# A change to a kernel

A Trainium2 kernel in raw Bass. Each change is traced through the code before it is run; then its result is given, and at the end why.

## The inputs

From the reference program:

~~~python
D_MODEL = 1024
BATCH = 1
SEQ = 256
DEPTH = 1
SSD_HEADS = 16
SSD_HEAD_DIM = 64
SSD_INNER = SSD_HEADS * SSD_HEAD_DIM
SSD_GROUPS = 2
SSD_STATE = 128
SSD_CONV = 4
SSD_CHUNK = 128
CONV_CH = SSD_INNER + 2 * SSD_GROUPS * SSD_STATE
SB_HEADS = 8
SB_HEAD_DIM = 64
SB_INNER = SB_HEADS * SB_HEAD_DIM
SB_BLOCK = 128
N_BRANCH = 2
MEM_LEN = 256
XA_HEADS = 4
XA_HEAD_DIM = 128
XA_INNER = XA_HEADS * XA_HEAD_DIM
N_EXPERTS = 32
TOP_K = 4
D_FF = D_MODEL
SWIGLU_LIMIT = 7.0
SWIGLU_ALPHA = 1.702
MOE_BLOCK = 256
EPS = 1e-6
SPLIT_Z = SSD_INNER
SPLIT_XBC = SPLIT_Z + CONV_CH
SPLIT_DT = SPLIT_XBC + SSD_HEADS
SPLIT_Q = SPLIT_DT + SB_INNER
SPLIT_K = SPLIT_Q + SB_INNER
SPLIT_V = SPLIT_K + SB_INNER
N_IN = SPLIT_V + N_BRANCH * D_MODEL
kernel_name = "hybrid_ssd_stickbreak_moe_block"
~~~

The reference program's inputs, by name, type and shape:

~~~text
x: float32 [1, 256, 1024]
mem: float32 [1, 256, 1024]
g_mix: float32 [1, 1024]
w_in: float32 [1, 1024, 6160]
conv_w: float32 [1, 4, 1536]
conv_b: float32 [1, 1536]
dt_bias: float32 [1, 16]
a_log: float32 [1, 16]
d_skip: float32 [1, 16]
g_ssd: float32 [1, 1024]
w_ssd_out: float32 [1, 1024, 1024]
w_sb_out: float32 [1, 512, 1024]
w_out: float32 [1, 1024, 1024]
g_xattn: float32 [1, 1024]
g_mem: float32 [1, 1024]
w_xq: float32 [1, 1024, 512]
w_xkv: float32 [1, 1024, 1024]
w_xo: float32 [1, 512, 1024]
g_moe: float32 [1, 1024]
w_router: float32 [1, 1024, 32]
b_router: float32 [1, 32]
w_gu: float32 [1, 32, 1024, 2048]
b_gu: float32 [1, 32, 2048]
w_down: float32 [1, 32, 1024, 1024]
b_down: float32 [1, 32, 1024]
g_final: float32 [1024]
~~~

## The kernel

This version passes the check below. Parts that the changes do not touch are left out, as marked.

~~~python
from contextlib import ExitStack
import numpy as np
import concourse.bass as bass
from concourse import mybir
F32 = mybir.dt.float32
F32R = mybir.dt.float32r
BF16 = mybir.dt.bfloat16
U32 = mybir.dt.uint32
I32 = mybir.dt.int32
ALU = mybir.AluOpType
ACT = mybir.ActivationFunctionType
AX = mybir.AxisListType
P = 128
D = 1024
T = 256
TB = T // P
KD = D // P
# ... lines 18 to 20 left out
NCB = (D + 2 * GRP * NST) // P
# ... lines 22 to 24 left out
NE, TOPK, FF = 32, 4, 1024
LIM, ALPHA = 7.0, 1.702
COL_Z, COL_XBC = 0, D
# ... lines 28 to 34 left out
SW = 512
SLOTS = 64
GE = 4
# ... lines 38 to 42 left out
PAIRS = 10
OLD_PAIRS = 8
GU_PR = KD // 2
EXP_PR = GU_PR + FF // P // 4
def stripes():
    s = [("xbc", "w_in", COL_XBC + SW * i, KD, "channel", "act") for i in range(3)]
    s += [("q", "w_in", COL_Q, KD, "channel", "dve"), ("k", "w_in", COL_K, KD, "channel", "dve"),
          ("v", "w_in", COL_V, KD, "token", "act")]
    s += [("z", "w_in", COL_Z + SW * i, KD, "token", "act") for i in range(2)]
    s += [("gate", "w_in", COL_G + SW * i, KD, "token", "act") for i in range(4)]
    for i in range(2):
        s += [("ssd_out", "w_ssd_out", SW * i, KD, "token", "dve"),
              ("sb_out", "w_sb_out", SW * i, SB_IN // P, "token", "dve")]
    s += [("xk", "w_xkv", 0, KD, "channel", "act")]
    s += [("out", "w_out", SW * i, KD, "token", "dve") for i in range(2)]
    s += [("xv", "w_xkv", H_XA * DX, KD, "token", "act")]
    s += [("xq", "w_xq", 0, KD, "channel", "act")]
    s += [("xo", "w_xo", SW * i, H_XA * DX // P, "token", "dve") for i in range(2)]
# ... lines 61 to 65 left out
CHUNKS = [(n, c) for n, st in enumerate(STRIPES) for c in range(st[3] // 4)]
# ... lines 67 to 69 left out
FRONT_CH = len(CHUNKS)
# ... lines 71 to 74 left out
    before = EMPTIED[:EMPTIED.index(n) + 1]
# ... lines 76 to 82 left out
LAST_RAW = FRONT_CH - RING_SPLIT
# ... lines 84 to 89 left out
def lo_tile(m, k):
    if m == 0:
        return ("dve", k + 1) if k < LO_HALF else ("pool", k - LO_HALF + 1)
    if m < LO_DVE:
        return "dve", KT * m - LO_HALF + k + 1
    return "pool", LO_HALF + KT * (m - LO_DVE) + k + 1
def lo_counts(m):
    return dict(lo_tile(m, k) for k in range(KT))
def lo_count(m):
    return lo_tile(m, KT - 1)
def hi_count(m, k):
    return k + 1 if m == 0 else KT + m
def halves_pair(m):
    return (HALF_SLOT + 2 * (m % SPLIT)) // 2
QUADS = 5
RING_QUADS = RING // 4
KV_QUAD, SPARE_QUAD = RING_QUADS, RING_QUADS + 1
QUAD_ORDER = [KV_QUAD, 0, 1, 2, SPARE_QUAD]
STEP_PR = BODY * EXP_PR
assert (LAST_RAW % RING_SPLIT, RING_SPLIT, X_SLOT) == (2, 5, 5)
assert STEP_PR % OLD_PAIRS == 0
assert PAIRS == 2 * QUADS and halves_pair(FRONT_CH - 3) == 3 and halves_pair(FRONT_CH - 1) == 5
DN_PR = EXP_PR - GU_PR
MAIN_PR = NE * EXP_PR
def gu_at(n, c):
    return c if n == 0 else n * EXP_PR - DN_PR + c
def dn_at(n, c):
    return (n + 1) * EXP_PR - DN_PR + GU_PR + c if n < NE - 1 else MAIN_PR - DN_PR + c
ONCE = PAIRS
# ... lines 119 to 125 stand in the diff
SHIFTED = 2 * HALVED
LAST_WHOLE = MAIN_PR // 2 - 11
def home(m):
    return (m - (ONCE < m < SHIFTED)) % PAIRS
def whole(quad):
    return HALVED <= quad <= LAST_WHOLE
def pair_sem(m):
    return home(m) - home(m) % 2 if whole(m // 2) else home(m)
def pair_filled(m):
    if m == ONCE:
        return 16
    return 16 * sum(i != ONCE and pair_sem(i) == pair_sem(m) and not (whole(i // 2) and i % 2)
                    for i in range(m + 1 if not whole(m // 2) else m - m % 2 + 1))
def last_user(m):
    return max(i for i in range(m - m % 2 if whole(m // 2) else m)
               if i != ONCE and (home(i) == home(m) or whole(m // 2) and home(i) // 2 == home(m) // 2))
TR_X, TR_Y, TR_MEM, TR_MERGED, TR_H1, TR_H2 = range(6)
NORMED = [0, 2, 4]
WARM = (14, 4)
XLO = {TR_MERGED: (2, 4)}
K_BANK = (5, 7, 4, 6)
H2_BANKS = (4, 5)
SQUARED = {"x": 1, "y": 5, "mem": 7, "h1": 8, "h2a": 9, "h2b": 10, "final0": 11, "final1": 12}
ROW_MIX, ROW_XATTN, ROW_MEM, ROW_SSD = 0, KD, 2 * KD, 3 * KD
ROW_CW = 4 * KD
ROW_CB = ROW_CW + CONV * NCB
ROW_FIN = ROW_CB + NCB
ROWS = ROW_FIN + KD
def build(nc, x_rows, columns, mem_rows, chunks, w_step, dt_bias, a_log, d_skip, g_moe, w_router, b_router,
          w_gu, b_gu, w_down, b_down, out):
    ctx = ExitStack()
    with ctx:
        def sb(name, shape, dt=F32):
            return ctx.enter_context(nc.sbuf_tensor(name, shape, dt))
# ... lines 160 to 167 left out
        h = sb("h", [P, TB, D])
# ... lines 169 to 184 left out
        aligned_of["xs"] = aligned()
        xs = sb("xs", [P, TB, D])
# ... lines 187 to 191 left out
        gates = sb("gates", [P, TB, 2 * D])
        xn_at = aligned()
        xn = sb("xn", [P, TB, D])
        kv_quad = nc.alloc_sbuf_tensor_at("kv_quad", [P, 4, CH], F32, offset=kv_at)
        aligned_of["scr"] = aligned()
        scr = sb("scr", [P, 4, 512])
        aligned_of["junk"] = aligned()
        junk_t = sb("junk", [P, 2 * TB * TABW])
        pcol = sb("pcol", [P, ROWS])
        ident = sb("ident", [P, P])
        ones = sb("ones", [P, P])
        u_strict = sb("u_strict", [P, P])
        front_tri = sb("front_tri", [P, 4, P])
        nones, u_incl, l_strict, nl_incl = (front_tri[:, i, :] for i in range(4))
        identx = sb("identx", [P, TABW])
        iota_s = sb("iota_s", [P, SLOTS])
        iota_e = sb("iota_e", [P, NE])
        wr = sb("wr", [P, KD, NE])
        gmoe = sb("gmoe", [P, KD])
        head_rows = sb("head_rows", [P, 3, H_SSD])
        brt = sb("brt", [P, NE])
        ss = sb("ss", [P, 16])
        mhalf = sb("mhalf", [P, 4])
        eps = sb("eps", [P, 1])
        lg = sb("lg", [P, TB, NE])
        top8 = sb("top8", [P, TB, 8])
        idx8 = sb("idx8", [P, TB, 8], U32)
        idxf = sb("idxf", [P, TB, TOPK])
        g4 = sb("g4", [P, TB, TOPK])
        rsm = sb("rsm", [P, 8])
        xas = sb("xas", [P, 3, 2 * H_XA])
        mask = sb("mask", [P, TB, NE], BF16)
# ... lines 224 to 230 stand in the diff
        w_dt_hi, w_dt_lo = (nc.alloc_sbuf_tensor_at(f"w_dt_{part}", [P, KD, H_SSD], F32R,
                                                    offset=aligned_of["qT"] + i * KD * H_SSD * 4)
                            for i, part in enumerate(("hi", "lo")))
        mem_lo = nc.alloc_sbuf_tensor_at("mem_lo", [P, KD, T], F32R, offset=aligned_of["xs"])
        mem_hi = nc.alloc_sbuf_tensor_at("mem_hi", [P, KD, T], F32R, offset=kv_at)
        sb_hi = nc.alloc_sbuf_tensor_at("sb_hi", [P, SB_IN // P, T], F32R, offset=aligned_of["qT"])
        sb_lo = nc.alloc_sbuf_tensor_at("sb_lo", [P, SB_IN // P, T], F32R, offset=aligned_of["scr"])
        o_hi, o_lo = (nc.alloc_sbuf_tensor_at(f"o_{name}", [P, H_XA, T], F32R,
                                              offset=aligned_of["scr"] + i * H_XA * T * 4)
                      for i, name in enumerate(("hi", "lo")))
        kT = kv[:, 0:D].rearrange("p (c t) -> p c t", t=T)
        v = kv[:, D:].rearrange("p (b d) -> p b d", b=TB)
        scr2 = small[:, 0:1024].rearrange("p (a b) -> p a b", a=2)
        cbm = small[:, 1024:1536].rearrange("p (c l) -> p c l", l=P)
        btok = small[:, 1536:1792].rearrange("p (g n) -> p g n", g=GRP)
        dt4 = small[:, 1792:2048].rearrange("p (a b h) -> p a b h", a=8, b=TB)
        junk = junk_t[:].bitcast(BF16)
        z = xbuf[:, 0:TB * D].rearrange("p (b d) -> p b d", b=TB)
        xw = xbuf[:, TB * D:TB * D + D]
        merged = z
        xdt = xn
        memx = xn
        xkT = xn[:, 0, :].rearrange("p (c t) -> p c t", t=T)
        xv = xn[:, 1, :].rearrange("p (b d) -> p b d", b=TB)
        dfac_hi, dfac_lo = (nc.alloc_sbuf_tensor_at(f"dfac_{part}", [P, 2, 512], F32R,
                                                    offset=gates_at + i * 2 * 512 * 4)
                            for i, part in enumerate(("hi", "lo")))
        da_hi = nc.alloc_sbuf_tensor_at("da_hi", [P, TB, H_SSD], F32R, offset=small_at + 1792 * 4)
        strict_r = nc.alloc_sbuf_tensor_at("strict_r", [P, P], F32R, offset=gates_at + 4 * 512 * 4)
        x_scale = nc.alloc_sbuf_tensor_at("x_scale", [P, T], F32, offset=gates_at + 3 * 2 * 512 * 4)
        efac = scr[:, 2:4, :]
        s0 = scr[:, 0:2, :]
        dtT = scr[0:H_SSD, 2, 0:T]
        gfac = scr2
        SBC = 3 * P
        xcf = xcT[:].rearrange("p c t -> p (c t)")
        sp = [xcf[:, 768 * i:768 * (i + 1)].rearrange("p (a b) -> p a b", a=2) for i in range(2)]
        wsb = [xcf[:, 768 * (2 + i):768 * (3 + i)].rearrange("p (a b) -> p a b", a=2) for i in range(2)]
        xqT = kT
        hn2 = xn
        prob = xbuf[:, 0:TB * D].rearrange("p (u m) -> p u m", m=T)
        probT = small[:].rearrange("p (h m t) -> p h m t", h=H_XA, m=TB)
        rankx, gatex = (junk_t[:, i * TB * TABW:(i + 1) * TB * TABW].rearrange("p (b e) -> p b e", b=TB)
                        for i in range(2))
        bgu = front_tri[:].rearrange("p a b -> p (a b)")
        hn_hi = nc.alloc_sbuf_tensor_at("hn_hi", [P, TB, D], F32R, offset=h_at)
        hn_lo = nc.alloc_sbuf_tensor_at("hn_lo", [P, TB, D], F32R, offset=xn_at)
# ... lines 278 to 284 stand in the diff
        gl = xbuf[:, 0:512]
        ul = xbuf[:, 512:1024]
        sg = xbuf[:, 1024:1536]
        actv = xbuf[:, 1536:2048]
        actT = xbuf[:, 2048:2560].rearrange("p (c s) -> p c s", c=8)
        yb = xbuf[:, 2560:3072]
        nT_flat = nT[:].rearrange("p k t -> p (k t)")
        actT_last = nT_flat[:, 0:512].rearrange("p (c s) -> p c s", c=8)
        hotT_last = nT_flat[:, 512:768].rearrange("p (b t) -> p b t", b=TB)
        onehot = scr[:, 0, :].rearrange("p (b e s) -> p b e s", b=TB, e=GE)
        onehot_r = nc.alloc_sbuf_tensor_at("onehot_r", [P, TB, GE, SLOTS], F32R, offset=aligned_of["scr"])
        gatehot = scr[:, 1:3, :].rearrange("p b (e u s) -> p b e u s", e=GE, u=2)
        oh4 = scr[:, 2, 0:TB * TOPK * NE].rearrange("p (b j e) -> p b j e", b=TB, j=TOPK)
        ohg = xbuf[:, 2048:2048 + TB * TOPK * NE].rearrange("p (b j e) -> p b j e", b=TB, j=TOPK)
        hotT = scr[:, 3, 2 * P:4 * P].rearrange("p (b t) -> p b t", b=TB)
        sel = scr[:, 3, 0:GE * SLOTS].rearrange("p (e s) -> p e s", e=GE)
        def pair_rows(t):
            return t[:].rearrange("p b (c q k) -> p b c k q", q=P, k=4)
        def paired(t):
            return t[:].rearrange("p b (c k q) -> p b c k q", k=4, q=P)
        def ring_slot(m):
            return ring[:, slot(m), :]
        def quad_home(q):
            r = QUAD_ORDER[q]
            return {KV_QUAD: kv_quad, SPARE_QUAD: spare_quad}[r][:, :, :] if r >= RING_QUADS else \
                ring[:, 4 * r:4 * r + 4, :]
        def pair_home(q):
            return quad_home(q // 2)[:, 2 * (q % 2):2 * (q % 2) + 2, :]
        def main_pair(m):
            return once[:, :, :] if m == ONCE else pair_home(home(m))
        def main_full(m):
            return once_in if m == ONCE else pair_full[pair_sem(m)]
        def quadrant(i):
            return slice(NE * i, NE * i + NE)
        ps = ctx.enter_context(nc.psum_tensor("ps", [P, 8, 512], F32))
        x_in, prm_in, dtw_in, mem_in, late_in, moe_in = map(
            sem, ("x_in", "prm_in", "dtw_in", "mem_in", "late_in", "moe_in"))
# ... lines 322 to 325 left out
        chunk_used = sem("chunk_used")
# ... lines 327 to 356 left out
        rt_done, rt_max, rt_exp, rt_mask, rk_done, rk_ready, gt_out = map(
            sem, ("rt_done", "rt_max", "rt_exp", "rt_mask", "rk_done", "rk_ready", "gt_out"))
# ... lines 359 to 372 left out
        def low_part(eng, ops, name, m, tiles=range(KT)):
            eng.wait_ge(slot_full[slot(m)], filled(m))
            for k in tiles:
                eng.wait_ge(hi_ready, hi_count(m, k))
                c = slice(k * SW, (k + 1) * SW)
# ... lines 378 to 383 left out
        def _(sp_):
# ... lines 385 to 403 left out
            def first_free(q):
                r, late = QUAD_ORDER[q // 2], q % 2
                if r == 0:
                    eng, count = lo_count(LAST_RAW + 1 if late else FRONT_CH - 1)
                    sp_.wait_ge(lo_ready[eng], count)
                elif r == 1 and not late:
                    eng, count = lo_count(LAST_RAW + 2)
                    sp_.wait_ge(lo_ready[eng], count)
                    sp_.wait_ge(chunk_used, products_done(FIRST["xq"]))
                elif r == KV_QUAD and not late:
                    sp_.wait_ge(xa_lg, H_XA)
                    sp_.wait_ge(chunk_used, products_done(FIRST["xv"]))
# ... lines 416 to 418 left out
                elif r != SPARE_QUAD:
                    sp_.wait_ge(chunk_used, next(m for m in range(FRONT_CH - SPLIT, FRONT_CH)
# ... lines 421 to 423 left out
            for m, (n, c) in enumerate(CHUNKS):
# ... lines 425 to 427 left out
                if m == 0:
                    half = LO_HALF * SW
# ... lines 430 to 439 left out
                if m == RING_SPLIT + 1:
                    sp_.dma_start(wr[:].rearrange("p (c k) n -> p c k n", k=4),
# ... lines 442 to 449 left out
                if m == CHUNK_AT[(FIRST["xk"], 0)]:
                    fetch_down(main_pair(dn_at(0, 0)), 0, 0, main_full(dn_at(0, 0)))
                if m == CHUNK_AT[(FIRST["xk"], 1)]:
                    sp_.wait_ge(sb_o, 4)
                    for i in range(4):
                        sp_.dma_start(bgu[quadrant(i), :], b_gu[0, :, i * SW:(i + 1) * SW]).then_inc(moe_in, 16)
                if m == CHUNK_AT[(FIRST["xv"], 0)]:
                    sp_.wait_ge(chunk_used, products_done(FIRST["sb_out"] + 2))
                    fetch_down(main_pair(dn_at(0, 1)), 0, 1, main_full(dn_at(0, 1)))
                if m == CHUNK_AT[(FIRST["xq"], 0)]:
                    first_free(1)
                    fetch_gate_up(main_pair(1), 0, 1, main_full(1))
            def pair_free(m):
                if m < dn_at(0, 0):
                    first_free(home(m))
                elif m == ONCE:
                    sp_.wait_ge(seeded, TB)
                    sp_.wait_ge(tr_done, 4 * TR_H2 + 4)
                    sp_.wait_ge(rt_done, TB)
                else:
                    sp_.wait_ge(chunk_used, FRONT_CH + last_user(m) + 1)
            for n, c in EARLY:
                m = gu_at(n, c)
                pair_free(m)
                fetch_gate_up(main_pair(m), n, c, main_full(m))
            for n in range(2, NE + 1):
                for c in range(GU_PR):
                    if n < NE:
                        m = gu_at(n, c)
# ... lines 479 to 492 stand in the diff
                        if not whole(m // 2):
                            pair_free(m)
                            fetch_down(main_pair(m), n - 1, c, main_full(m),
                                       tail_full if m == MAIN_PR - 1 else None)
                        elif c == 0:
                            pair_free(m)
                            fetch_down_quad(m, n - 1)
            def overflow_pairs(it, g):
                for j in range(BODY):
                    for c in range(EXP_PR):
                        m = j * EXP_PR + c
                        sp_.wait_ge(chunk_used, it * STEP_PR + (FRONT_CH + MAIN_PR + m - OLD_PAIRS + 1))
                        w, full = pair_home(m % OLD_PAIRS), over_full[m % OLD_PAIRS]
                        if c < GU_PR:
                            fetch_gate_up(w, g * BODY + j, c, full)
                        else:
                            fetch_down(w, g * BODY + j, c - GU_PR, full)
            with sp_.If(overflow_cond(sp_)):
                sp_.wait_ge(chunk_used, FRONT_CH + MAIN_PR)
                with sp_.Fori(0, NPASS - 1) as p_:
                    with sp_.Fori(0, NIT) as g:
                        overflow_pairs(p_ * NIT + g, g)
            for b in range(TB):
                sp_.wait_ge(out_ready, b + 1)
                sp_.dma_start(out[0, b * P:(b + 1) * P, :], xn[:, b, :]).then_inc(out_sem, 16)
            sp_.wait_ge(out_sem, 16 * TB)
        @block.gpsimd
        def _(pool):
            def root(name, c0, cols, width, dve_sums=0):
# ... lines 522 to 524 left out
                s = ss[:, c0:c0 + cols]
# ... lines 526 to 528 left out
                nc.gpsimd.tensor_tensor(s, s, mhalf[:, 0:cols], ALU.pow).then_inc(rstd, 1)
            roots = [0]
            nc.gpsimd.memset(ident[:], 0.0).then_inc(consts, 1)
# ... lines 532 to 536 left out
            nc.gpsimd.affine_select(out=ident[:], in_=ident[:], compare_op=ALU.not_equal, fill=1.0, base=0,
# ... lines 538 to 549 left out
            for i in range(4):
                one = ident[quadrant(i), quadrant(i)]
                if i:
                    pool.wait_ge(consts, 5 + 4 + 2 + 2 * i)
                nc.gpsimd.tensor_copy(identx[quadrant(i), 0:NPASS * NE].rearrange("p (a e) -> p a e", e=NE),
                                      one.unsqueeze(1).broadcast_to([NE, NPASS, NE])).then_inc(consts, 1)
                pool.wait_ge(consts, 5 + 4 + 2 + 2 * i + 1)
                nc.gpsimd.tensor_copy(identx[quadrant(i), NPASS * NE:], one[:, 0:TABW - NPASS * NE]).then_inc(consts, 1)
# ... lines 558 to 561 left out
            nc.gpsimd.tensor_tensor(wr[:], wr[:], gmoe[:].unsqueeze(2).broadcast_to([P, KD, NE]),
# ... lines 563 to 567 left out
            root("y", 4, 4, D // GRP)
            low_part(pool, nc.gpsimd, "pool", 23)
            root("mem", 2, 2, D)
            for m in range(24, 38):
                low_part(pool, nc.gpsimd, "pool", m)
            root("h1", 8, 2, D, 2)
            for m in range(38, FRONT_CH):
                low_part(pool, nc.gpsimd, "pool", m)
            root("h2a", 10, 1, D)
            root("h2b", 11, 1, D)
            pool.wait_ge(rounded, 1)
            nc.gpsimd.tensor_tensor(back_lo[:], hn2[:, :, SW:], back_hi[:], ALU.subtract).then_inc(hn_lo_ready, 1)
            pool.wait_ge(rounded, 3)
            nc.gpsimd.tensor_tensor(hn_lo[:], hn2[:], hn_hi[:], ALU.subtract).then_inc(hn_lo_ready, 1)
            root("final0", 12, 1, D)
            root("final1", 13, 1, D)
        N_CONST = 5 + 4 + 2 + 4 * 2
        @block.tensor
        def _(pe):
# ... lines 587 to 609 left out
            def channel_products(n, src, c, b0, tiles):
# ... lines 611 to 627 left out
                i.then_inc(chunk_used, 1)
            def first_products(c, b0, passes):
# ... lines 630 to 646 left out
                i.then_inc(chunk_used, 1)
# ... lines 648 to 661 left out
            def token_products(n, src, c, b0, tiles, blocks=range(TB), middle=None):
# ... lines 663 to 678 left out
                if b == TB - 1:
                    i.then_inc(chunk_used, 1)
                elif n == FIRST["xo"] + 1:
                    i.then_inc(xo_half, 1)
            def transposes(n, src):
                for half in range(2):
                    for b in range(TB):
                        if half == 0:
                            pe.wait_ge(stripe_out["dve"], emptied(FIRST["sb_out"] + 2)[1])
                        for k in range(4):
                            i = nc.tensor.transpose(ps[:, 4 + 2 * b + half, k * P:(k + 1) * P],
                                                    src[:, b, (4 * half + k) * P:(4 * half + k + 1) * P], ident[:])
                        i.then_inc(tr_done, 1)
            def pair_transposes(src, quarters):
                for j in quarters:
                    for k in (2 * j, 2 * j + 1):
                        for b in range(TB):
                            i = nc.tensor.transpose(ps[:, K_BANK[j], k % 2 * T + b * P:k % 2 * T + (b + 1) * P],
                                                    src[:, b, k * P:(k + 1) * P], ident[:])
# ... lines 698 to 701 left out
            def scale_row():
                pe.wait_ge(consts, 5)
                pe.wait_ge(rstd, 1)
                for b in range(TB):
                    i = mm(ps[:, 5, b * P:(b + 1) * P], ss[:, b:b + 1].broadcast_to([P, P]), ident[:],
# ... lines 707 to 727 left out
            for b in range(TB):
                i = nc.tensor.transpose(ps[:, 4, b * H_SSD:(b + 1) * H_SSD], dtT[:, b * P:(b + 1) * P],
                                        ident[0:H_SSD, 0:H_SSD])
# ... lines 731 to 743 left out
            def xs_transposes(half):
                if half:
                    pe.wait_ge(xs_out, 2)
                for b in range(TB):
                    for k in range(4):
                        i = nc.tensor.transpose(ps[:, 6 + b, k * P:(k + 1) * P],
                                                xcT[:, 4 * half + k, b * P:(b + 1) * P], ident[:])
# ... lines 751 to 755 left out
            for g in range(GRP):
                i = nc.tensor.transpose(ps[:, 4, g * P:(g + 1) * P], xcT[:, 8 + g, 0:P], ident[:])
# ... lines 758 to 807 left out
            def sb_logits(i):
# ... lines 809 to 815 left out
                for e in range(2):
                    r = slice(64 * e, 64 * e + 64)
# ... lines 818 to 868 left out
            pair_transposes(xs, (0, 1))
            stripe(FIRST["gate"] + 3, xT, parts=(1,), blocks=second)
            pe.wait_ge(sb_out, 4)
            pair_transposes(xs, (2, 3))
# ... lines 873 to 902 left out
            for hd in range(H_XA):
                pe.wait_ge(xa_prob, hd + 1)
                for mb in range(TB):
                    for b in range(TB):
                        i = nc.tensor.transpose(ps[:, 4 + hd, mb * T + b * P:mb * T + (b + 1) * P],
                                                prob[:, 2 * hd + b, mb * P:(mb + 1) * P], ident[:])
# ... lines 909 to 922 left out
            def h_transposes(half, b, bank):
                for k in range(4):
                    i = nc.tensor.transpose(ps[:, bank, k * P:(k + 1) * P], pair_rows(h)[:, b, half, k, :], ident[:])
                i.then_inc(tr_done, 1)
            def router(half, b):
                for k in range(4 * half, 4 * half + 4):
                    i = mm(ps[:, 6 + b, 0:NE], nT[:, k, b * P:(b + 1) * P], wr[:, k, :],
# ... lines 930 to 950 left out
            def bias(e):
                for i in range(4):
                    q, half = i // 2, i % 2
                    mm(ps[64 * half:64 * half + 64, 4 + q, :], sel[quadrant(i), e, :], bgu[quadrant(i), :],
# ... lines 955 to 961 left out
            pe.wait_ge(moe_in, 64)
            pe.wait_ge(sel_ready, 1)
            bias(0)
            def gather(k0):
                for k in range(2):
                    c = slice((k0 + k) * P, (k0 + k + 1) * P)
                    for b in range(TB):
                        hot = onehot_r[:, b, :, :].rearrange("p e s -> p (e s)")
                        mm(ps[:, 7, k * T:(k + 1) * T], hn_hi[:, b, c], hot, start=(b == 0), stop=False)
                        i = mm(ps[:, 7, k * T:(k + 1) * T], hn_lo[:, b, c], hot, start=False, stop=(b == 1))
                i.then_inc(gathered, 1)
            def first_gather(k0):
                if k0 == 0:
                    pe.wait_ge(hot_ready, 1)
                    pe.wait_ge(normed_act, 2)
                bank = 7 - k0 // 2 % 2
                for k in range(2):
                    for b in range(TB):
                        i = mm(ps[:, bank, k * T:(k + 1) * T], hn2[:, b, (k0 + k) * P:(k0 + k + 1) * P],
                               onehot[:, b, :, :].rearrange("p e s -> p (e s)"), start=(b == 0), stop=(b == 1))
                i.then_inc(gathered, 1)
            def back_gather(k0):
                pe.wait_ge(rounded, 2)
                pe.wait_ge(hn_lo_ready, 1)
                pe.wait_ge(gather_out, k0 // 2 - 1)
                bank = 7 - k0 // 2 % 2
                for k in range(2):
                    c = slice((k0 - 4 + k) * P, (k0 - 3 + k) * P)
                    for b in range(TB):
                        mm(ps[:, bank, k * T:(k + 1) * T], back_hi[:, b, c], first_hot[:, b, :],
                           start=(b == 0), stop=False)
                        i = mm(ps[:, bank, k * T:(k + 1) * T], back_lo[:, b, c], first_hot[:, b, :],
                               start=False, stop=(b == 1))
                i.then_inc(gathered, 1)
            def turn_gates():
                pe.wait_ge(rt_mask, 3)
# ... lines 998 to 1005 stand in the diff
                for b in range(TB):
                    if b and each:
                        i.then_inc(done, 1)
                    for half in range(2):
                        r = slice(64 * half, 64 * half + 64)
# ... lines 1011 to 1019 stand in the diff
                    g = pcol[:, ROW_FIN + 4 * half + c:ROW_FIN + 4 * half + c + 1].broadcast_to([P, P])
                    i = mm(ps[:, 7, c * P:(c + 1) * P], g, ident[:], start=True, stop=True)
                i.then_inc(fin_done, 1)
            def gate_up(j, homes, with_gathers=False, between=None):
                xg = xgT[j // GE]
                for k in range(KD):
                    if with_gathers and k % 2 == 0:
                        pe.wait_ge(gather_out, k // 2 + 1)
                    if k % 2 == 0:
                        full, count, gu = homes(k // 2)
                        pe.wait_ge(full, count)
                    w = gu[:, k % 2, :]
                    for q in range(2):
                        for half in range(2):
                            i = mm(ps[64 * half:64 * half + 64, 4 + q, :],
                                   xg[:, k, (j % GE) * SLOTS:(j % GE + 1) * SLOTS],
                                   w[:, q * FF + half * 512:q * FF + half * 512 + 512],
                                   start=False, stop=(k == KD - 1), skip_group_check=True)
                    if k % 2:
                        i.then_inc(chunk_used, 1)
                    if with_gathers and k == 3:
                        back_gather(4)
                        back_gather(6)
                    if between is not None and k == 3:
                        between()
            def down(homes, tail=False, between=None, turned=actT):
                for k in range(FF // P):
                    if between is not None and k == 4:
# ... lines 1048 to 1058 left out
                    if k % 4 == 3:
                        i.then_inc(chunk_used, 1)
            def main_home(m):
                return main_full(m), pair_filled(m), main_pair(m)
            def turn_hot(j, bank=6):
                for b in range(TB):
                    i = nc.tensor.transpose(ps[:, bank, b * P:(b + 1) * P],
                                            gatehot[:, b, j % GE].rearrange("p u s -> p (u s)"), ident[:])
                i.then_inc(ht_done, 1)
            def turn_act():
                for c in range(8):
                    for half in range(2):
                        r = slice(64 * half, 64 * half + 64)
                        i = mm(ps[r, 7, c * 64:(c + 1) * 64], actv[r, c * 64:(c + 1) * 64], ident[r, r],
# ... lines 1073 to 1078 left out
            for n in range(NE):
# ... lines 1080 to 1083 left out
                    pe.wait_ge(gather_out, n + GE)
                gate_up(n % BODY, lambda c, n=n: main_home(gu_at(n, c)), with_gathers=n == 0,
                        between=turn_first if n == 1 else None)
                if n == 0:
                    pe.wait_ge(gu_read, 1)
                    bias(1)
                    continue
                pe.wait_ge(at_out, n)
                ks = GATHERED_IN.get(n, ())
                if n == GE - 1 or ks and n % GE == 0:
                    pe.wait_ge(hot_ready, n // GE + 2)
                if n == GE - 1:
                    pe.wait_ge(hn_lo_ready, 2)
                if ks:
                    gather(ks[0])
                pe.wait_ge(ht_out, n)
                def second_gather():
                    pe.wait_ge(gather_out, GATHERS_BY[n - 1] + 1)
                    gather(ks[1])
                def turn_last():
                    pe.wait_ge(gu_read, NE)
                    pe.wait_ge(act_ready, NE)
                    turn_act()
                    turn_hot(NE - 1, 4)
                down(lambda c, n=n: main_home(dn_at(n - 1, c)),
                     between=turn_last if n == NE - 1 else second_gather if len(ks) > 1 else None)
                if len(ks) > 2:
                    pe.wait_ge(gather_out, GATHERS_BY[n - 1] + 2)
                    gather(ks[2])
# ... lines 1113 to 1120 stand in the diff
                    pe.wait_ge(gu_read, n + 1)
                    bias((n + 1) % GE)
                if n == 1:
                    pe.wait_ge(seeded, TB)
                pe.wait_ge(yb_ready, n + 1)
                combine()
                if n == NE - 1:
                    break
                if len(ks) > 3:
                    pe.wait_ge(gather_out, GATHERS_BY[n - 1] + 3)
                    gather(ks[3])
                if n == TURNED_IN:
                    turn_gates()
                if ks:
                    pe.wait_ge(gather_out, GATHERS_BY[n])
                if n in FIN_IN:
                    pe.wait_ge(fin_out, n - FIN_IN[0] + 1)
                pe.wait_ge(act_ready, n + 1)
                turn_act()
                if n == TURNED_IN:
                    pe.wait_ge(gt_out, 1)
                    pe.wait_ge(rk_ready, 1)
                turn_hot(n)
            pe.wait_ge(ht_out, NE)
            pe.wait_ge(at_out, NE)
            down(lambda c: main_home(dn_at(NE - 1, c)), tail=True, turned=actT_last)
            def overflow_experts(it):
                def over_home(m):
                    return (over_full[m % OLD_PAIRS],
                            it * (16 * STEP_PR // OLD_PAIRS) + 16 * (m // OLD_PAIRS + 1), pair_home(m % OLD_PAIRS))
                for j in range(BODY):
# ... lines 1152 to 1170 left out
                    down(lambda c: over_home(j * EXP_PR + GU_PR + c))
# ... lines 1172 to 1193 left out
        def _(act):
# ... lines 1195 to 1207 left out
            def splits_to(last):
                for m in range(split[0], min(last + 1, FRONT_CH)):
                    if m >= SPLIT:
                        act.wait_ge(chunk_used, m - SPLIT + 1)
                    act.wait_ge(slot_full[slot(m)], filled(m))
                    af(w_hi[:, m % SPLIT, :], ring_slot(m), ACT.Copy).then_inc(hi_ready, 1)
                    split[0] = m + 1
            def empty(n, func=ACT.Copy, scale=1.0, ahead=True):
# ... lines 1216 to 1218 left out
                act.wait_ge(chunk_used, products_done(n))
# ... lines 1220 to 1225 left out
                else:
                    dst = {"v": lambda: v[:, :, :], "xv": lambda: xv,
                           "z": lambda: z[:, :, i * SW:(i + 1) * SW],
                           "gate": lambda: gates[:, :, i * SW:(i + 1) * SW]}[name]()
# ... lines 1230 to 1235 left out
            def root(c0, cols):
                act.wait_ge(sq_done, sq[0])
                s = ss[:, c0:c0 + cols]
                af(s, s, ACT.Sqrt, bias=eps[:], scale=1.0 / D).then_inc(deviation, 1)
            act.wait_ge(consts, 4)
            step(af(rsm[:, 0:1], eps[:], ACT.Sqrt, bias=eps[:], scale=1.0 / D))
            def first_high(tiles):
                act.wait_ge(*((first_in, 16) if tiles[0] < LO_HALF else (slot_full[slot(0)], filled(0))))
                for k in tiles:
                    c = slice(k * SW, (k + 1) * SW)
                    af(w_hi[:, 0, c], ring_slot(0)[:, c], ACT.Copy).then_inc(hi_ready, 1)
                split[0] = 1
            def high_tiles(tr, hi, gain, quarters, ready):
                for j in quarters:
                    act.wait_ge(tr_done, 4 * tr + j + 1)
                    for k in (2 * j, 2 * j + 1):
                        af(hi[:, k, :], ps[:, K_BANK[j], k % 2 * T:(k % 2 + 1) * T], ACT.Copy,
# ... lines 1253 to 1259 left out
            af(w_dt_hi[:], w_dt[:], ACT.Copy).then_inc(dt_hi, 1)
# ... lines 1261 to 1264 left out
            for n in range(3):
                splits_to(products_done(n) + SPLIT - 2)
                act.wait_ge(chunk_used, products_done(n))
# ... lines 1268 to 1275 left out
            af(dtT, ps[0:H_SSD, 4, 0:T], ACT.Copy).then_inc(dt_taken, 1)
# ... lines 1277 to 1288 left out
            def xs_copy(half):
                act.wait_ge(xs_tr, half + 1)
                for b in range(TB):
                    af(xs[:, b, half * 512:(half + 1) * 512], ps[:, 6 + b, :], ACT.Copy).then_inc(xs_out, 1)
# ... lines 1293 to 1296 left out
            af(btok[:].rearrange("p g n -> p (g n)"), ps[:, 4, 0:GRP * NST], ACT.Copy).then_inc(xs_out, 1)
            act.wait_ge(consts, 9)
            act.wait_ge(da_ready, 2)
            def low_factor(j):
# ... lines 1301 to 1303 left out
                for i4 in range(4):
                    af(dfac_lo[:, j % 2, i4 * P:(i4 + 1) * P], u_incl, ACT.Copy,
# ... lines 1306 to 1331 left out
            af(s0, ps[:, 6:8, :], ACT.Copy).then_inc(st_out, 1)
# ... lines 1333 to 1362 left out
            for b in range(TB):
                for g in range(GRP):
                    squares(xs[:, b, g * 512:(g + 1) * 512], 4 + 2 * b + g)
# ... lines 1366 to 1383 left out
            for half in range(2):
                for b in range(TB):
                    act.wait_ge(tr_done, 4 * TR_MERGED + 2 * half + b + 1)
                    af(xT_hi[:, 4 * half:4 * half + 4, b * P:(b + 1) * P],
                       ps[:, 4 + 2 * b + half, :].rearrange("p (k t) -> p k t", k=4),
                       ACT.Copy).then_inc(xhi_ready, 1)
# ... lines 1390 to 1401 left out
            af(xqT[:, 0:2, :], ps[:, 2 * (n % 2), :].rearrange("p (c t) -> p c t", t=T), ACT.Copy,
               scale=DX ** -0.5).then_inc(xq_out, 1)
            act.wait_ge(chunk_used, products_done(n))
            af(xqT[:, 2:4, :], ps[:, 2 * (n % 2) + 1, :].rearrange("p (c t) -> p c t", t=T), ACT.Copy,
# ... lines 1406 to 1413 left out
            for hd in range(2, H_XA):
                act.wait_ge(xa_tr, hd + 1)
                af(probT[:, hd].rearrange("p m t -> p (m t)"), ps[:, 4 + hd, :], ACT.Copy).then_inc(xa_trout, 1)
            for i in range(2):
                act.wait_ge(xa_o, i + 1)
                af(o_hi[:, 2 * i:2 * i + 2, :].rearrange("p h t -> p (h t)"), ps[:, 4 + i, :],
                   ACT.Copy).then_inc(xa_oout, 1)
            def h2_copy(half, b, bank, nth):
                act.wait_ge(tr_done, 4 * TR_H2 + nth)
                af(nT[:, 4 * half:4 * half + 4, b * P:(b + 1) * P], ps[:, bank, :].rearrange("p (k t) -> p k t", k=4),
                   ACT.Copy).then_inc(h2_act, 1)
            def norm_block(b):
                act.wait_ge(rstd, 5 + b)
                af(paired(hn2)[:, b], pair_rows(h)[:, b], ACT.Copy, scale=ss[:, 10 + b:11 + b]).then_inc(normed_act, 1)
# ... lines 1428 to 1436 left out
            for b in range(TB):
                af(ps[:, 2 * b:2 * b + 2, :].rearrange("p a d -> p (a d)"), h[:, b], ACT.Copy).then_inc(seeded, 1)
            act.wait_ge(normed_act, 2)
            af(back_hi[:], hn2[:, :, SW:], ACT.Copy).then_inc(rounded, 1)
            act.wait_ge(hot_ready, 1)
            af(first_hot[:], onehot.rearrange("p b e s -> p b (e s)"), ACT.Copy).then_inc(rounded, 1)
            act.wait_ge(rt_max, 1)
            for b in range(TB):
                af(g4[:, b, :], top8[:, b, 0:TOPK], ACT.Exp, bias=rsm[:, b:b + 1],
                   accum_out=rsm[:, 2 + b:3 + b]).then_inc(rt_exp, 1)
            def gate(n):
                act.wait_ge(gl_ready, n + 1)
                af(sg, gl, ACT.Sigmoid, scale=ALPHA).then_inc(sg_ready, 1)
            def take_hot(n, dst=hotT, bank=6):
                act.wait_ge(ht_done, n + 1)
                af(dst.rearrange("p b t -> p (b t)"), ps[:, bank, 0:2 * P], ACT.Copy).then_inc(ht_out, 1)
            def take_act(n, dst=actT):
                act.wait_ge(at_done, n + 1)
                af(dst.rearrange("p c s -> p (c s)"), ps[:, 7, :], ACT.Copy).then_inc(at_out, 1)
            def take_gain(i):
                act.wait_ge(fin_done, i + 1)
                half = slice(i % 2 * SW, (i % 2 + 1) * SW)
                af(gfin[:, half], ps[:, 7, :], ACT.Copy).then_inc(fin_out, 1)
            for n in range(NE):
                gate(n)
                if n in FIN_IN:
                    take_gain(n - FIN_IN[0])
                if n == 2:
                    act.wait_ge(chunk_used, FRONT_CH + ONCE + 1)
                    act.wait_ge(gathered, GE)
# ... lines 1467 to 1473 stand in the diff
                else:
                    take_act(n, actT_last)
                    take_hot(n, hotT_last, 4)
            with act.If(overflow_cond(act)):
                act.wait_ge(comb_done, NE - 1)
                act.wait_ge(ht_out, NE)
                af(hotT, hotT_last, ACT.Copy).then_inc(hot_kept, 1)
                with act.Fori(1, NPASS) as p_:
                    with act.Fori(0, NIT) as g:
                        for j in range(BODY):
                            n = (p_ * NIT + g) * BODY + j
                            gate(n)
                            take_hot(n)
                            take_act(n)
                act.wait_ge(chunk_used, FRONT_CH + NPASS * NE * EXP_PR)
                act.wait_ge(ht_out, NPASS * NE)
                af(hotT_last, hotT, ACT.Copy).then_inc(hot_kept, 1)
                take_gain(2)
                take_gain(3)
            for b in range(TB):
                act.wait_ge(y_done, b + 1)
                squares(ps[:, 2 * b:2 * b + 2, :].rearrange("p a d -> p (a d)"), 12 + b)
        @block.vector
        def _(dve):
            V = nc.vector
            count = [0]
            def step(ins):
                count[0] += 1
                ins.then_inc(dve_step, 1)
# ... lines 1503 to 1539 left out
            def channel_stripe(n):
                dve.wait_ge(chunk_used, products_done(n))
# ... lines 1542 to 1614 left out
            for b in range(TB):
                i = V.tensor_tensor(xdt[:, b, :].rearrange("p (h d) -> p h d", d=PD),
                                    xs[:, b, :].rearrange("p (h d) -> p h d", d=PD), heads(dt4[:, 4, b, :]), ALU.mult)
# ... lines 1618 to 1621 left out
            def skip_term(b):
                xb = xs[:, b, :].rearrange("p (h d) -> p h d", d=PD)
                step(V.tensor_tensor(xb, xb, heads(head_rows[:, 2, :]), ALU.mult))
            def take_y(b, half):
                dve.wait_ge(ydiag, 4 * b + 2 * half + 2)
                yy = xs[:, b, half * 512:(half + 1) * 512]
# ... lines 1628 to 1658 left out
            step(V.tensor_tensor(xs[:, 1, :], xs[:, 1, :], gfac[:].rearrange("p a b -> p (a b)"), ALU.add))
# ... lines 1660 to 1690 left out
            V.tensor_tensor(xs[:], xs[:], z, ALU.mult).then_inc(y_full, 1)
# ... lines 1692 to 1698 left out
            for b in range(TB):
                step(V.tensor_scalar(xs[:, b, 0:512], xs[:, b, 0:512], ss[:, 4 + 2 * b:5 + 2 * b], None, ALU.mult))
                V.tensor_scalar(xs[:, b, 512:], xs[:, b, 512:], ss[:, 5 + 2 * b:6 + 2 * b], None,
# ... lines 1702 to 1716 left out
            for n in range(2):
                c = slice(n * SW, (n + 1) * SW)
                s = FIRST["ssd_out"] + 2 * n
                dve.wait_ge(chunk_used, products_done(s))
# ... lines 1721 to 1724 left out
                dve.wait_ge(chunk_used, products_done(s))
                step(V.tensor_tensor(stick, stick, gates[:, :, D + n * SW:D + (n + 1) * SW], ALU.mult))
# ... lines 1727 to 1730 left out
            for half in range(2):
                for b in range(TB):
                    dve.wait_ge(xhi_ready, 2 * half + b + 1)
                    k, t = slice(4 * half, 4 * half + 4), slice(b * P, (b + 1) * P)
                    V.tensor_tensor(xT_lo[:, k, t], ps[:, 4 + 2 * b + half, :].rearrange("p (k t) -> p k t", k=4),
                                    xT_hi[:, k, t], ALU.subtract).then_inc(xlo_ready, 1)
            def add_stripe(name, n):
                s = FIRST[name] + n
                hc = h[:, :, n * SW:(n + 1) * SW]
                dve.wait_ge(chunk_used, products_done(s))
# ... lines 1741 to 1750 left out
            for hd in range(H_XA):
                dve.wait_ge(xa_lg, hd + 1)
                u = slice(2 * hd, 2 * hd + 2)
# ... lines 1754 to 1756 left out
            for hd in range(H_XA):
                dve.wait_ge(xa_exp, 2 * hd + 2)
                u = slice(2 * hd, 2 * hd + 2)
# ... lines 1760 to 1772 left out
            def add_block(b):
                hc = h[:, b, SW:2 * SW]
# ... lines 1775 to 1786 left out
            dve.wait_ge(chunk_used, products_done(n))
# ... lines 1788 to 1832 left out
            V.tensor_reduce(gate_d[:], ohg.rearrange("p b j e -> p b e j"), AX.X, ALU.add).then_inc(rt_mask, 1)
# ... lines 1834 to 1836 left out
            for p_ in range(NPASS):
                c = slice(p_ * NE, (p_ + 1) * NE)
                if p_:
                    step(V.tensor_scalar(rankx[:, :, c], r0, -float(SLOTS * p_), None, ALU.add))
                step(V.tensor_copy(gatex[:, :, c], gate_d[:]))
# ... lines 1842 to 1855 left out
            def activations(n, used):
                dve.wait_ge(chunk_used, used)
# ... lines 1858 to 1867 left out
            def take_down(used, combined):
                dve.wait_ge(chunk_used, used)
# ... lines 1870 to 1872 left out
            for n in range(NE):
# ... lines 1874 to 1877 left out
                activations(n, FRONT_CH + gu_at(n, GU_PR))
# ... lines 1879 to 1883 left out
                if n > 0:
                    take_down(FRONT_CH + dn_at(n - 1, DN_PR), n - 1 if n > 1 else None).then_inc(yb_ready, 1)
# ... lines 1886 to 1888 left out
                if n == TURNED_IN:
                    dve.wait_ge(gt_out, 1)
# ... lines 1891 to 1893 left out
            def overflow_experts(it):
                for j in range(BODY):
                    n = it * BODY + (NE + j)
                    take_down(it * STEP_PR + (FRONT_CH + MAIN_PR + j * EXP_PR), n - 1).then_inc(yb_ready, 1)
                    if j % GE == 0:
                        selections(it * 2 + (NIT * 2 + j // GE), n)
                    activations(n, it * STEP_PR + (FRONT_CH + MAIN_PR + j * EXP_PR + GU_PR))
# ... lines 1901 to 1904 left out
            with dve.If(overflow_cond(dve)):
# ... lines 1906 to 1913 left out
                dve.wait_ge(chunk_used, FRONT_CH + NPASS * NE * EXP_PR)
                dve.wait_ge(comb_done, NPASS * NE - 1)
                dve.wait_ge(fin_out, 4)
            take_down(FRONT_CH + NE * EXP_PR, NE - 1).then_inc(yb_last, 1)
# ... lines 1918 to 1923 left out
_INS = ["x_rows", "columns", "mem_rows", "chunks", "w_step", "dt_bias", "a_log", "d_skip", "g_moe",
        "w_router", "b_router", "w_gu", "b_gu", "w_down", "b_down"]
def laid_out(inputs):
# ... lines 1927 to 1935 left out
    for n, c in CHUNKS:
        _, mat, col, _, _, _ = STRIPES[n]
        chunks.append(by_partition(np.asarray(inputs[mat])[0, c * 4 * P:(c + 1) * 4 * P, col:col + SW]).reshape(P, CH))
# ... lines 1939 to 1941 left out
def kernel(**inputs):
# ... lines 1943 to 1951 left out
    args.append(nc.dram_tensor("out_h", (1, T, D), F32, kind="ExternalOutput").ap())
# ... lines 1953 to 1955 left out
~~~

## The check

Each version is built for the chip and then run in the instruction-level simulator with its race detector on. The run must end, and the outputs must be finite and agree with the reference within bounds. A version can fail by a data race, a semaphore race, a deadlock, NaN or inf, wrong values, a read of memory that it has not written, or a refusal by the build. The simulator fills memory that was never written with NaN and refuses most reads of bytes that still belong to an earlier tile.

## Change 1, to the kernel above

~~~diff
--- before.py
+++ after.py
@@ -119,7 +119,8 @@
 GATHERED_IN = {3: (0, 2, 4, 6), **{n: (2 * (n % GE),) for n in range(GE, NE - GE)}}
 GATHERS_BY = {n: GE + sum(len(GATHERED_IN.get(i, ())) for i in range(n + 1)) for n in range(NE)}
 TURNED_IN = 6
-BIASED_IN = (29, 30)
+BIASED_IN = (8, 9, 10, 11)
+BDN_COLS = D // 4
 FIN_IN = (28, 29)
 EARLY = [(0, 3), (1, 0), (1, 1), (0, 2), (0, 0), (1, 2), (1, 3)]
 HALVED = 5 * QUADS
@@ -224,7 +225,7 @@
         ones_b = sb("ones_b", [P, P], BF16)
         strict_b = sb("strict_b", [P, P], BF16)
         gate_d = sb("gate_d", [P, TB, NE])
-        gateT = sb("gateT", [2 * NE, TB, P])
+        gateT = sb("gateT", [P, TB, P])
         cnt_f = sb("cnt_f", [P, 1])
         cnt_i = sb("cnt_i", [P, 1], I32)
         w_dt = nc.alloc_sbuf_tensor_at("w_dt", [P, KD, H_SSD], F32, offset=aligned_of["xs"])
@@ -278,7 +279,7 @@
         back_hi, back_lo = (nc.alloc_sbuf_tensor_at(f"back_{part}", [P, TB, SW], F32R, offset=xbuf_at + i * TB * SW * 4)
                             for i, part in enumerate(("hi", "lo")))
         first_hot = nc.alloc_sbuf_tensor_at("first_hot", [P, TB, GE * SLOTS], F32R, offset=aligned_of["scr"] + 512 * 4)
-        bdn = xs[:, 0, 0:SW]
+        bdn = wr[:].rearrange("p k n -> p (k n)")
         gfin = xs[:, 1, :]
         xgT = [xs[:].rearrange("p b d -> p (b d)").rearrange("p (k s) -> p k s", k=KD),
                nT]
@@ -479,14 +480,13 @@
                         if not whole(m // 2):
                             pair_free(m)
                             fetch_gate_up(main_pair(m), n, c, main_full(m))
+                            if m == ONCE:
+                                for i in range(4):
+                                    sp_.dma_start(bdn[quadrant(i), :], b_down[0, :, i * BDN_COLS:(i + 1) * BDN_COLS]
+                                                  ).then_inc(moe_in, 16)
                         elif c % 2 == 0:
                             pair_free(m)
                             fetch_quad(m, n, c)
-                if n == NE - 3:
-                    sp_.wait_ge(chunk_used, FRONT_CH + gu_at(NE - GE - 1, GU_PR))
-                    for half in range(2):
-                        sp_.dma_start(bdn[quadrant(half), :], b_down[0, :, half * SW:(half + 1) * SW]
-                                      ).then_inc(moe_in, 16)
                 for c in range(DN_PR):
                     if n >= 2:
                         m = dn_at(n - 1, c)
@@ -998,8 +998,8 @@
                 mm(ps[:, 6, T:T + NE], ones_b[:], mask[:, 0, :], start=True, stop=False)
                 mm(ps[:, 6, T:T + NE], ones_b[:], mask[:, 1, :], start=False, stop=True).then_inc(rk_done, 1)
                 for b in range(TB):
-                    for half in range(2):
-                        t = mm(ps[quadrant(half), 6, b * P:(b + 1) * P], gate_d[:, b, :], ident[:],
+                    for i in range(4):
+                        t = mm(ps[quadrant(i), 6, b * P:(b + 1) * P], gate_d[:, b, :], ident[:],
                                start=True, stop=True)
                 t.then_inc(rk_done, 1)
             def combine(done=comb_done, each=False, hot=hotT):
@@ -1011,9 +1011,10 @@
                         i = mm(ps[:, 2 * b + half, :], hot[r, b, :], yb[r, :], start=False, stop=False,
                                skip_group_check=True)
                 i.then_inc(done, 1)
-            def down_bias(b):
-                for half in range(2):
-                    mm(ps[:, 2 * b + half, :], gateT[quadrant(half), b, :], bdn[quadrant(half), :],
+            def down_bias(b, part):
+                for i in (part, part + 2):
+                    cols = slice(part * BDN_COLS, (part + 1) * BDN_COLS)
+                    mm(ps[:, 2 * b + i // 2, cols], gateT[quadrant(i), b, :], bdn[quadrant(i), :],
                        start=False, stop=False, skip_group_check=True)
             def final_gain(half):
                 for c in range(4):
@@ -1113,8 +1114,8 @@
                 if n in FIN_IN:
                     final_gain(n - FIN_IN[0])
                 if n in BIASED_IN:
-                    pe.wait_ge(moe_in, 64 + 32)
-                    down_bias(n - BIASED_IN[0])
+                    pe.wait_ge(moe_in, 64 + 64)
+                    down_bias(*divmod(n - BIASED_IN[0], 2))
                 if n < NE - 1:
                     if n % GE == GE - 1:
                         pe.wait_ge(sel_ready, n // GE + 2)
@@ -1467,7 +1468,7 @@
                     af(hn_hi[:], hn2[:], ACT.Copy).then_inc(rounded, 1)
                 if n == TURNED_IN:
                     act.wait_ge(rk_done, 3)
-                    af(gateT[:].rearrange("p b t -> p (b t)"), ps[0:2 * NE, 6, 0:T], ACT.Copy).then_inc(gt_out, 1)
+                    af(gateT[:].rearrange("p b t -> p (b t)"), ps[:, 6, 0:T], ACT.Copy).then_inc(gt_out, 1)
                 if n < NE - 1:
                     take_act(n)
                     take_hot(n)
~~~

### Trace

1. Hunks in order.
 - Constants: `BIASED_IN` moves from (29, 30) to (8, 9, 10, 11); `BDN_COLS` = 256.
 - `gateT` grows from 64 to 128 partitions.
 - `bdn` moves from `xs[:, 0, 0:SW]` to the flattened `wr`, [128, 256].
 - SP: four `b_down` loads after the fetch of pair `ONCE`, each adding 16 to `moe_in`. The two loads at n = 29 and their `chunk_used` wait go.
 - PE `turn_gates`: four quadrant outputs in bank 6 instead of two.
 - PE `down_bias(b, part)`: two matmuls into 256 columns of banks 2b and 2b+1.
 - PE call: waits `moe_in` >= 128, arguments from `divmod(n - 8, 2)`.
 - ACT: copies all 128 partitions of bank 6 to `gateT`.

2. Shapes and columns. `wr` is [P, 8, 32] F32, so `bdn` is [128, 256]. A load with i = 3 puts columns 768:1024 of 32 experts on partitions 96 to 127. The calls are n = 8 → (0, 0), 9 → (0, 1), 10 → (1, 0), 11 → (1, 1). For (0, 0), i is 0 and 2: `b_down` columns 0:256 go to bank 0 at 0:256, and columns 512:768 go to bank 1 at 0:256. For (0, 1), i is 1 and 3: columns 256:512 go to bank 0 at 256:512, and 768:1024 to bank 1 at 256:512. For (1, 1) the banks are 2 and 3. Every output column receives its bias once, so the arithmetic holds.

3. Is `gateT` whole? For b = 0 and 1, outputs `ps[quadrant(i), 6, b * P:(b + 1) * P]` with i in 0..3 cover partitions 0 to 127 and columns 0 to 255. Each is `gate_d[:, b, :]` transposed, [32, 128], with `start=True`, `stop=True`. The last matmul alone increments `rk_done`. The Trainium skill's TensorE page says matmuls complete in program order, so this covers all eight. ACT waits `rk_done` 3 and copies. PE waits `gt_out` 1 in trip 6, before trip 8 reads. The rank sums sit in columns 256:288. Clearing bits does not clear their data, and their two matmuls come before the transposes. This place holds.

4. Accumulation in banks 0 to 3. The bias matmuls use `start=False`, and PE has waited `seeded` TB at n = 1. They run in trips 8 to 11, after the down projection of expert n-1 and before the combine. They add to the same running total that `combine` adds to. A sum taken earlier changes only rounding. In one call, i = part and i = part + 2 use different row tiles but different banks. Across n = 8 and 9, the calls are separated by the waits on `gu_read` and `yb_ready`. No further conflict is visible in these lines.

5. Could the new bytes in `wr` destroy router weights still in use? `gu_at(2, 0)` = 2*6 - 2 + 0 = 10 = `ONCE`. Pair 10 lies in quad 5, below `HALVED` = 25, so the branch with `pair_free(m)` runs exactly once for it. That waits `seeded` >= 2, `tr_done` >= 4*TR_H2 + 4 and `rt_done` >= 2. The router reads `wr[:, k, :]` for the two blocks; its increment is on a left-out line, but the name and count match one per block. Pool's scaling of `wr` precedes the router. On the printed lines nothing reads `wr` as router weights afterwards.

6. Could removing the n = 29 wait expose something? It protected `xs`, which held gathered tokens in `xgT[0]`. `bdn` no longer lives there. The wait was `chunk_used` >= FRONT_CH + gu_at(27, 4), and it gated only the `b_down` loads directly. It also ordered the second group of `moe_in` increments after much of PE's program, which needs its own test.

7. Is PE's first wait on `moe_in` still met only by the bias loads of `bgu`? At the second xk chunk, SP issues four `bgu` loads, each `.then_inc(moe_in, 16)`, total 64. PE later executes `pe.wait_ge(moe_in, 64)`, then `pe.wait_ge(sel_ready, 1)`, then `bias(0)`, which reads `bgu`. Before the change, the next increments were issued only after PE had finished expert 27's gate and up products. Those lie far past this wait, so the two groups could not mix.

8. The same question with the new order. SP issues the four `b_down` loads after `seeded`, `tr_done` and `rt_done`.
 - `rt_done` comes from the router products. The router stands before the `moe_in` wait in PE's program.
 - `tr_done` at H2's fourth transpose is earlier still.
 - `seeded` is two ACT copies of `h` into banks 0 to 3; the printed neighbours wait `normed_act`, `hot_ready` and `rt_max`, none downstream of PE's `moe_in` wait.
 SP can therefore issue while PE has not passed `moe_in` >= 64. All eight loads then add to one semaphore.

9. Does anything close that window? No printed SP line between the `bgu` loads and the new ones waits `moe_in`. The Trainium skill's DMA page states that completion is not FIFO per issuing engine, and that two DMAs in flight on one semaphore can fill each other's counts. Numbers, if nothing else closes it: three `bgu` loads land (48), the fourth is outstanding, one `b_down` load lands (64), PE passes and `bias(0)` reads an unfinished quadrant of `bgu`. In ordinary timing `bgu` was issued much earlier and would have landed, so values would likely be right. The lack of ordering remains for a detector.

10. The second wait, 128, equals 64 + 4*16, the sum of all eight, and is sound. The loads stand ahead of trip 8 in SP's order, since pair 10 feeds expert 2, so no cycle forms. `gateT` at 128 partitions uses the same bytes per partition, because a tensor with fewer partitions reserves them on all 128.

11. Weighing. Addresses, columns, banks and counts all hold. The fault is the wait at 64, which increments from `b_down` loads can help meet because nothing orders their issue after that wait. It is a property of the order, present on every schedule, and concerns the semaphore before any memory access. The expected report is a semaphore race on `moe_in`. The remaining doubt is a left-out line that waits `moe_in` earlier.

Verdict before the run: it fails with a semaphore race (chance of passing: 17 in 100).

### Result

The version passed the check. It also gave the right result on a Trainium2 chip.

## Why change 1 passed

A near version failed with a data race:

~~~text
PsumBankConflict: PSUM bank conflict (core 0): PE WRITE(ps) and the earlier PE WRITE(ps) both use PSUM bank 0, partitions 0-31, and nothing orders them: the earlier instruction is PE instruction #2400 and engine PE is only synchronized with PE instructions through #2343. PSUM collision: two Tensor Engine matmuls from different row tiles (stationary operands at SBUF partitions 0 and 32, tiling mode 32x128) write the same PSUM bank quadrant (partitions 0-127 and 0-127) without ordering. The PE array runs different row tiles of one tiling mode concurrently; on trn2 this is NRT error 1004 (PSUM_COLLISION) at 4 or more fp32 columns per matmul and silently wrong sums at 1-2 columns.
[cut]
~~~

From that version to this one:

~~~diff
--- before.py
+++ after.py
@@ -120,5 +120,5 @@
 GATHERS_BY = {n: GE + sum(len(GATHERED_IN.get(i, ())) for i in range(n + 1)) for n in range(NE)}
 TURNED_IN = 6
-BIASED_IN = (8, 9)
+BIASED_IN = (8, 9, 10, 11)
 BDN_COLS = D // 4
 FIN_IN = (28, 29)
@@ -1012,7 +1012,7 @@
                                skip_group_check=True)
                 i.then_inc(done, 1)
-            def down_bias(b):
-                for i in range(4):
-                    cols = slice(i % 2 * BDN_COLS, (i % 2 + 1) * BDN_COLS)
+            def down_bias(b, part):
+                for i in (part, part + 2):
+                    cols = slice(part * BDN_COLS, (part + 1) * BDN_COLS)
                     mm(ps[:, 2 * b + i // 2, cols], gateT[quadrant(i), b, :], bdn[quadrant(i), :],
                        start=False, stop=False, skip_group_check=True)
@@ -1116,5 +1116,5 @@
                 if n in BIASED_IN:
                     pe.wait_ge(moe_in, 64 + 64)
-                    down_bias(n - BIASED_IN[0])
+                    down_bias(*divmod(n - BIASED_IN[0], 2))
                 if n < NE - 1:
                     if n % GE == GE - 1:
~~~

The easiest break is in `down_bias`. `gateT[quadrant(i), ...]` and `bdn[quadrant(i), :]` put each i on its own 32-row tile. The message gives the rule: two row tiles of one tiling mode must not write one PSUM bank quadrant unordered. The near version wrote disjoint columns and was still reported.

The near version looped `for i in range(4)`. For b = 0, i = 0 and i = 1 both write bank 0, from partitions 0 and 32, back to back. The bank and the operand partitions are those of the report.

Here `for i in (part, part + 2)` with `2 * b + i // 2` gives banks 0 and 1 in trips 8 and 9, and banks 2 and 3 in trips 10 and 11. The two matmuls of a call never share a bank.

The second row tile of a bank comes one trip later, from `divmod(n - BIASED_IN[0], 2)`. Between them, trip 8 runs `turn_act()` after its bias. ACT's `take_act` waits `at_done` and raises `at_out`, and PE in trip 9 passes `pe.wait_ge(at_out, n)` before `down_bias`. With matmuls completing in program order (the Trainium skill's TensorE page), the earlier bias writes have finished. The increment of `at_done` inside `turn_act` is likely; its line is not printed.

The trace in hindsight. Step 9 went wrong. It took the lack of ordering that it could not rule out as one that "remains for a detector", and step 11 called it "present on every schedule" and expected a semaphore race; the run reported none. Step 8's "SP can therefore issue" also claimed more than was printed, since the lines just before the `seeded` copies are left out. The `bgu` loads are issued at the second `xk` chunk, and the `b_down` loads only after `seeded`, `tr_done` and `rt_done`. A possible mix deserved less weight. The checker reported none, and it accepts an increment that the wait did not count when it is ordered after the wait or after the increments that the wait counted; the chip result was right, which alone would not prove that an early fill is impossible.

Step 4 found the different banks within a call but closed the next trip with wrong waits. Trip 8's `gu_read` and `yb_ready` follow from products issued before that trip's `down_bias`, and trip 9's stand after its own bias. Neither covers trip 8's bias writes. Following `turn_act()`, `take_act` and `pe.wait_ge(at_out, n)` shows the chain that does.

To carry over. When a matmul is split over 32-row operand quadrants, list row tile and PSUM bank quadrant for every pair, disjoint columns included, and trace a wait or an explicit drain that covers the earlier write before two row tiles of one tiling mode meet in one bank quadrant.
